# A change to a kernel

A Trainium2 kernel in raw Bass. Each change is traced through the code before it is run; then its result is given, and at the end why.

## The inputs

From the reference program:

~~~python
D_MODEL = 1024
BATCH = 1
SEQ = 512
DEPTH = 1
EPS = 1e-6
CHUNK = 128
SSD_INNER = D_MODEL
SSD_HEADDIM = 64
SSD_HEADS = SSD_INNER // SSD_HEADDIM
SSD_GROUPS = 2
SSD_STATE = 128
SSD_CONV = 4
SSD_CONV_DIM = SSD_INNER + 2 * SSD_GROUPS * SSD_STATE
LRU_WIDTH = D_MODEL
LRU_BLOCKS = 4
LRU_BLOCK = LRU_WIDTH // LRU_BLOCKS
LRU_CONV = 4
LRU_C = 8.0
RET_HEADS = 4
RET_QK_DIM = D_MODEL // (2 * RET_HEADS)
RET_V_DIM = D_MODEL // RET_HEADS
RET_WIDTH = RET_HEADS * RET_V_DIM
ROPE_BASE = 10000.0
FFN_DIM = 3 * D_MODEL
FFN_CONV = 3
N_BRANCHES = 3
IN_SPLITS = (SSD_INNER, SSD_CONV_DIM, SSD_HEADS, LRU_WIDTH, LRU_WIDTH,
             RET_HEADS * RET_QK_DIM, RET_HEADS * RET_QK_DIM, RET_WIDTH, RET_WIDTH,
             N_BRANCHES * D_MODEL)
IN_PROJ_DIM = sum(IN_SPLITS)
DEPTH_2 = 2
N_A_LAYERS = DEPTH_2 // 2
N_B_LAYERS = DEPTH_2 - N_A_LAYERS
D_FF = 2816
FFN_HALF = 0.5
MEM_TOKENS = 256
MEM_HEADS = 4
MEM_HEAD_DIM = 64
MEM_WIDTH = MEM_HEADS * MEM_HEAD_DIM
def setup_inputs(seed=0):
    out = dict(first_inputs(seed))
    for name, value in second_inputs(seed + 1).items():
        if name != "x":
            out[name + "_2"] = value
    return out
def setup_inputs(seed=0):
    import zlib
    import numpy as np
    out = dict(_drawn_inputs(seed))
    spreads = {}
    factors = {'ssd_conv_b': 2.708,
     'ssd_norm': 3.94,
     'lru_b_a': 8.0,
     'lru_b_i': 8.0,
     'norm_ffn': 2.726,
     'ffn_conv_b': 3.8,
     'mem_norm_g_2': 8.0,
     'g_mem_q_2': 8.0,
     'g_mem_k_2': 8.0,
     'g_q_lora_2': 8.0,
     'g_q_nope_2': 8.0,
     'g_q_rope_2': 8.0,
     'kv_norm_g_2': 8.0,
     'g_ckv_2': 8.0,
     'g_k_nope_2': 8.0,
     'g_k_rope_2': 8.0}
    for name, (base, spread) in spreads.items():
        noise = np.random.default_rng([zlib.crc32(name.encode()), seed]).standard_normal(out[name].shape)
        drawn = base * np.exp(spread * noise) if base else spread * noise
        out[name] = __import__('jax').numpy.asarray(drawn.astype(out[name].dtype))
    for name, factor in factors.items():
        out[name] = (out[name] * factor).astype(out[name].dtype)
    return out
~~~

## The kernel

This version passes the check below. Parts that the changes do not touch are left out, as marked.

~~~python
from contextlib import ExitStack
import numpy as np
import concourse.bass as bass
from concourse import mybir
F32 = mybir.dt.float32
F32R = mybir.dt.float32r
I32 = mybir.dt.int32
ALU = mybir.AluOpType
ACT = mybir.ActivationFunctionType
AX = mybir.AxisListType
P = 128
S = 512
D = 1024
DT = D // P
CH = S // P
EPS = 1e-6
KB = 8
RAW, HL = 4, 2
BANKS = 4
AUX = 4
SSD_HEADS, SSD_P, SSD_GROUPS = 16, 64, 2
XBC = 12
LRU_BLOCKS, LRU_C = 4, 8.0
# ... lines 24 to 28 left out
CONV_T = 6
NEG = -1e30
WIDTH = [S - P * c for c in range(CH)]
OFF = [0, WIDTH[0], WIDTH[0] + WIDTH[1] + WIDTH[3], WIDTH[0] + WIDTH[1]]
CAUSAL = sum(WIDTH)
STAGES = [
    ("lru_x", 8, 8, 0), ("gate1", 8, 8, 0), ("lru", 12, 24, 8), ("xbc", 12, 12, 0), ("dt", 1, 1, 0),
# ... lines 36 to 54 left out
ST, PANELS = schedule()
# ... lines 56 to 123 left out
    def columns(self, u, which, e=None):
# ... lines 125 to 128 left out
class Steps:
    def __init__(self, sem):
        self.sem, self.n, self.reg = sem, 0, None
    def up(self, ins):
        ins.then_inc(self.sem, 1)
# ... lines 134 to 141 left out
def build(nc, A, out):
    with ExitStack() as ctx:
        def sb(stack, name, shape, dt=F32):
            return stack.enter_context(nc.sbuf_tensor(name, shape, dt))
        def sem(name):
            return ctx.enter_context(nc.semaphore(name))
        raw = sb(ctx, "raw", [P, RAW, KB * P])
        w_hi = sb(ctx, "w_hi", [P, HL, KB * P], F32R)
        w_lo = sb(ctx, "w_lo", [P, HL, KB * P], F32R)
# ... lines 151 to 154 left out
        tmp = sb(ctx, "tmp", [P, 4, S])
        cpad = sb(ctx, "cpad", [P, 2, S + 4])
        acc = sb(ctx, "acc", [P, S])
        rstd = sb(ctx, "rstd", [P, S])
# ... lines 159 to 163 left out
        with ExitStack() as one:
            with ExitStack() as r1:
                xb = sb(r1, "xb", [P, DT, S])
# ... lines 167 to 241 left out
        ps = ctx.enter_context(nc.psum_tensor("ps", [P, 8, S], F32))
        mem1_squares = [buf[:, j, MEM * e:MEM * e + MEM]
                        for buf in (stage, cpad[:, :, 4:]) for j in range(2) for e in range(2)]
        u_hi, u_lo = br_hi, br_lo
        half_rate, neg_rate, half_bias = small[:, 0:8], small[:, 64:72], (small[:, 48:56], small[:, 56:64])
        acs = acc[0:SSD_HEADS]
        dt_tok, acs_tok, tail, whole_chunk = (tok[:, k] for k in range(4))
        grown = [grown2[:, 0], grown2[:, 1], cpad[:, 0, 4:], cpad[:, 1, 4:]]
        states = [[tmp[:, 0], tmp[:, 1]], [tmp[:, 2], tmp[:, 3]], [spare[:, 0], spare[:, 1]]]
        x_squares = [tmp[:, k] for k in range(4)] + [stage[:, k] for k in range(2)] + [acc[:], spare[:, 0]]
        by_token = lambda ap: ap.rearrange("p a (b n) -> p (a b) n", n=MEM)
        mem1_hi, mem1_lo = by_token(h_hi[:, 4:8]), by_token(h_lo[:, 4:8])
        mem_k1, mem_v1 = (spare[:, j].rearrange("p (a n) -> p a n", n=MEM) for j in range(2))
        mem_vt1 = rstd[:].rearrange("p (a n) -> p a n", n=MEM)
        cq_hi, cq_lo = h_hi[:, 0:3], h_lo[:, 0:3]
        H2 = F2 - DT
        h2_hi, h2_lo = mid_hi[:, H2:], mid_lo[:, H2:]
        class Joined:
            def __init__(self, first, last):
                self.first, self.last = first, last
            def __getitem__(self, at):
                return self.first[:, at[1]] if at[1] < H2 else self.last[:, at[1] - H2]
        gain_loaded = sem("gain_loaded")
# ... lines 265 to 270 stand in the diff
        side_loaded = sem("side_loaded")
        out_stored = sem("out_stored")
        consts_ready = sem("consts_ready")
        hi_ready = sem("hi_ready")
        lo_ready = sem("lo_ready")
        lo_by_pool = sem("lo_by_pool")
        panel_done = sem("panel_done")
        drained = sem("drained")
        posted = sem("posted")
        conv_done = sem("conv_done")
        dve_step = sem("dve_step")
        acc_ready = sem("acc_ready")
        ss_done = sem("ss_done")
        rms_done = sem("rms_done")
        tile_squared = sem("tile_squared")
        h_ready = sem("h_ready")
        aux_done = sem("aux_done")
        aux_used = sem("aux_used")
        ms_ready = sem("ms_ready")
# ... lines 290 to 293 left out
        lru_gate = sem("lru_gate")
# ... lines 295 to 317 left out
        act_squared = sem("act_squared")
# ... lines 319 to 330 left out
        mem_att = [
            Attention(mem_sems, MEM_HEADS, 2, 0, 0, all_keys, MEM_D ** -0.5, True, probs, p_tok, (ps[:, 5], ps[:, 6]),
                      (ps[:, 7],), (ps[:, 4],), 1, 80, lambda t: (cat_hi[:, CONV_T + t], cat_lo[:, CONV_T + t])),
            Attention(mem_sems, MEM_HEADS, 2, MEM_HEADS * CH // 2, MEM_HEADS // 2, all_keys, MEM_D ** -0.5, True, mem_probs,
                      mem_p_tok, (ps[:, 2], ps[:, 3]), (ps[:, 1],), (ps[:, 0],), 1, 80,
# ... lines 336 to 339 left out
        mla_first = Attention(mla_sems, BESIDE, 1, 0, 0, causal_keys, QK_DIM ** -0.5, False, probs, p_tok,
                              (ps[:, 5], ps[:, 6]), (ps[:, 7],), (ps[:, 4],), 1, 144, lambda t: (h_hi[:, t], h_lo[:, t]))
        mla_rest = Attention(mla_sems, MLA_HEADS - BESIDE, 1, BESIDE * CH, BESIDE, causal_keys, QK_DIM ** -0.5, False, probs,
                             p_tok, (ps[:, 5], ps[:, 6], ps[:, 2], ps[:, 3]), (ps[:, 7], ps[:, 1]),
                             (ps[:, 0], ps[:, 4]), 2, 144, lambda t: (h_hi[:, BESIDE + t], h_lo[:, BESIDE + t]))
# ... lines 345 to 347 left out
        IDENT, ONES = mat["ident"], mat["ones"]
        eps_col = small[:, 160:161]
        whole = [(5, 0), (6, 0), (7, 0), (6, WIDTH[1])]
        def bank(t):
            return ps[:, t % BANKS]
        def vcol(name, c, i=None, step=0):
            return col(vec, VCOL[name] + c, i, step)
        CV = {"lru_x": 0, "xbc": 8, "f1_in": 20}
# ... lines 356 to 411 left out
        def _(pool):
# ... lines 413 to 428 left out
            pool.dma_start(tmp[:], A["ret_decay"]).then_inc(side_loaded, 16)
# ... lines 430 to 452 left out
        def _(pe):
# ... lines 454 to 467 left out
            def tile_part(n, t, hi, lo, part, parts, ktiles, i=None, nstep=0, tstep=0, ready=None, cols=S, more=None,
                          between=None):
                pe.wait_ge(lo_of(n), at(split_count(n), i, nstep))
                if part == 0:
                    bank_free(t, i, tstep)
                ks = range(part * KB, min(part * KB + KB, ktiles))
                for k in ks:
                    if between and k == between[0]:
                        between[1]()
                    if ready:
                        pe.wait_ge(ready[0], ready[1](k))
                    if more and more[1](k):
                        pe.wait_ge(more[0], more[1](k))
                    mm = three(bank(t)[:, 0:cols], *blocks(n, k - part * KB), hi[:, k], lo[:, k],
                               k == 0, k == ktiles - 1)
                mm.then_inc(panel_done, 1)
            def gemm(name, hi, lo, ready=None, ktiles=KB, groups=None, after_first=None, more=None,
                     between=None):
                st, parts = ST[name], -(-ktiles // KB)
                def body(i, o):
                    first = i is not None or o == 0
                    for b in range(4):
                        for part in range(parts):
                            start = first and b == 0
                            tile_part(st.n + (4 * o + b) * parts + part, st.t + 4 * o + b, hi, lo, part, parts, ktiles,
                                      i, 4 * parts, 4, ready if start else None, more=more if start else None,
                                      between=between if start else None)
                        if after_first and i is None and o == b == 0:
                            after_first()
                if groups is None:
                    repeat(pe, name, 4, body, peel=after_first is not None)
                for o in groups or ():
                    body(None, o)
            def h_tile(k):
                return hs[0] - DT + k + 1
            def norm_sum(ready, value, cols=S, tiles=DT):
                pe.wait_ge(ready, value)
                if aux[0]:
                    pe.wait_ge(aux_used, aux[0])
                nc.tensor.matmul(ps[:, AUX, 0:cols], ONES, acc[:, 0:cols], start=True, stop=True).then_inc(ss_done, 1)
                norms[0] += 1
                hs[0] += tiles
            def late_sum(two=False):
                late[0] += DT
                norm_sum(tile_squared, late[0], tiles=0)
                if two:
                    nc.tensor.matmul(ps[:, AUX + 1], ONES, spare[:, 0], start=True, stop=True).then_inc(ss_done, 1)
            def new_x(name):
                return posted, lambda k: ST[name].s + k + 1
            def aux_tile():
# ... lines 518 to 522 left out
                return ps[:, AUX + (aux[0] - 1) % 4]
            sum_at, spread_at = {}, {}
            def sums(*names):
                for name in names:
                    n, dst = NORM[name], aux_tile()
                    ones = mat["ones64"][:, 0:P:64] if n.heads == 2 else ONES[:, 0:1]
                    for j in range(n.tiles):
                        pe.wait_ge(act_squared if n.by_scalar else sq_ready, n.squared[j])
                    for c in range(n.cols // P):
                        for j in range(n.tiles):
                            mm = nc.tensor.matmul(dst[:, n.heads * c:n.heads * c + n.heads],
                                                  tmp[:, n.slots[j], P * c:P * c + P], ones,
# ... lines 535 to 553 left out
            def memory_sum(value):
                pe.wait_ge(acc_ready, value)
                nc.tensor.matmul(aux_tile()[:, 0:MEM], ONES, acc[:, 0:MEM], start=True, stop=True).then_inc(aux_done, 1)
            def memory_sum1():
                dst = aux_tile()
                for k in range(DT):
                    pe.wait_ge(mem_squared, k + 1)
                    mm = nc.tensor.matmul(dst[:, 0:MEM], ONES, mem1_squares[k], start=k == 0, stop=k == DT - 1)
# ... lines 562 to 575 left out
                if first and tile >= len(a.outs):
                    pe.wait_ge(a.pv_taken, a.t0 + tile - len(a.outs) + 1)
                mm = value(a.outs[tile % len(a.outs)], hd)
                if last:
                    mm.then_inc(a.pv_done, 1)
            def att_unit(a, score, value, u):
                pe.wait_ge(a.prob_ready, a.u0 + u + 1)
                if u >= len(a.turned):
                    pe.wait_ge(a.pt_copied, a.u0 + u - len(a.turned) + 1)
                dst, w = a.turned[u % len(a.turned)], a.width(u)
                for c in range(w // P):
                    for e in range(a.chunks):
                        o = P * (a.chunks * c + e)
                        mm = nc.tensor.transpose(dst[:, o:o + P], a.prob(u)[:, w * e + P * c:w * e + P * c + P], IDENT)
                mm.then_inc(a.pt_done, 1)
                if u + a.ahead < a.n:
                    att_scores(a, score, u + a.ahead)
                for hd in a.due(u, 0):
# ... lines 594 to 606 stand in the diff
            for b in range(LRU_BLOCKS):
                n, t = st.n + 3 * b, st.t + 6 * b
                pe.wait_ge(lo_of(n), split_count(n))
                pe.wait_ge(conv_done, conv0 + 2 * b + 2)
                for m in range(4):
                    bank_free(t + m)
                    for k in range(2):
                        mm = three(bank(t + m), *blocks(n, 2 * m + k), xb_hi[:, 2 * b + k], xb_lo[:, 2 * b + k],
                                   k == 0, k == 1)
                mm.then_inc(panel_done, 1)
                for j in range(2):
                    tile_part(n + 1 + j, t + 4 + j, h_hi, h_lo, 0, 1, KB)
            gemm("xbc", h_hi, h_lo)
            tile_part(ST["dt"].n, ST["dt"].t, h_hi, h_lo, 0, 1, KB)
            def br1_tiles(first, last):
                st = ST["br1"]
                for j in range(first, last):
                    tile_part(st.n + j, st.t + j, br_hi, br_lo, 0, 1, KB,
                              ready=(posted, lambda k: ST["lru"].s + k + 1) if j == 0 else None)
# ... lines 626 to 654 left out
            def gate_tile(j):
                tile_part(st.n + j, st.t + (j if j < 2 else 2 * j - 1), h_hi, h_lo, 0, 1, KB)
# ... lines 657 to 668 left out
            def spread(hd):
# ... lines 670 to 672 left out
                dst = ps[:, 4 + hd % 2]
# ... lines 674 to 684 left out
            def chunk_state(g, c, b):
# ... lines 686 to 689 left out
                nc.tensor.matmul(ps[:, b], b_tok[:, g, c], xw_tok[:, c, S * g:S * g + S], start=True, stop=True)\
                    .then_inc(state_done, 1)
            def y_carried(p):
# ... lines 693 to 696 left out
                for c in range(1, CH):
                    mm = nc.tensor.matmul(ps[:, 6, P * c:P * c + P], states[c - 1][g][:, P * (p % 4):P * (p % 4) + P],
# ... lines 699 to 720 left out
            gemm("z", h_hi, h_lo, groups=(0, 1))
            gemm("v", h_hi, h_lo, groups=[0])
            norm_sum(posted, ST["z"].s + 8)
            gemm("v", h_hi, h_lo, groups=[1])
            gemm("br0", br_hi, br_lo, (h_ready, h_tile))
            gemm("qk", h_hi, h_lo)
            for j in range(DT):
                tile_part(ST["g"].n + j, ST["g"].t + j, h_hi, h_lo, 0, 1, KB)
# ... lines 729 to 738 left out
            def ret_scores(hd):
                if hd:
                    pe.wait_ge(ret_masked, hd)
                for c in range(CH):
                    b, o = whole[c]
                    mm = nc.tensor.matmul(ps[:, b, o:o + WIDTH[c]], qk[:, 4 + hd, P * c:P * c + P], qk[:, hd, P * c:S],
# ... lines 745 to 747 left out
            for hd in range(RET_HEADS):
# ... lines 749 to 760 left out
                for j in range(2):
                    tile_part(st.n + 2 * hd + j, st.t + 4 * hd + 2 + j, h_hi, h_lo, 0, 1, KB)
                    if j == 0:
                        norm_sum(acc_ready, 1 + hd, tiles=0)
            gemm("br2", br_hi, br_lo, (posted, lambda k: ST["ret_y"].s + k + 1), groups=(0, 1))
            gemm("wo", mg_hi, mg_lo, (posted, lambda k: ST["br2"].s + k + 1))
            gemm("f1_in", h_hi, h_lo, new_x("wo"), after_first=late_sum)
            gemm("f1_out", mid1_hi, mid1_lo, (posted, lambda k: ST["f1_in"].s + k + 1), F1)
            def ffn(name, ready, two=False, h=(h_hi, h_lo), mid=(mid_hi, mid_lo)):
                gemm(name + "_in", *h, ready, after_first=lambda: late_sum(two))
# ... lines 771 to 794 left out
            def conv_part(st, j, ready=None):
                tile_part(st.n + j, st.t + j, h_hi, h_lo, 0, 1, KB, ready=ready)
# ... lines 797 to 800 left out
            for j in range(2):
                tile_part(ST["qm0"].n + j, ST["qm0"].t + j, h_hi, h_lo, 0, 1, KB)
# ... lines 803 to 806 left out
            for j in range(4):
                tile_part(ST["mem0"].n + j, ST["mem0"].t + j, mem_hi, mem_lo, 0, 1, KB, ready=(h_ready, h_tile), cols=MEM)
# ... lines 809 to 826 left out
            gemm("wo0", cat_hi, cat_lo, (posted, lambda k: ST["conv0"].s + min(k, CONV_T - 1) + 1),
                 between=(CONV_T, lambda: att_unit(mem_att[0], score, value, last)),
                 more=(mem_att[0].pv_taken, lambda k: k - CONV_T + 1 if k >= CONV_T else 0), groups=(0, 1))
            ffn("s0b", new_x("wo0"))
            gemm("s1a_in0", h_hi, h_lo, new_x("s0b_out"), after_first=late_sum)
            st = ST["ckv"]
            hs[0] += DT
            for j in range(3):
                tile_part(st.n + j, st.t + j, h2_hi, h2_lo, 0, 1, KB, ready=(h_ready, h_tile))
# ... lines 836 to 838 left out
            for j in range(5):
                tile_part(st.n + j, st.t + j, h_hi, h_lo, 0, 1, KB, ready=new_x("s1a_out") if j == 0 else None)
# ... lines 841 to 883 left out
            for j in range(4):
                tile_part(ST["mem1"].n + j, ST["mem1"].t + j, mem1_hi, mem1_lo, 0, 1, KB, ready=(h_ready, h_tile), cols=MEM)
# ... lines 886 to 926 left out
            gemm("wo1", h_hi, h_lo, (mla_rest.pv_taken, lambda k: min(max(k + 1, MLA_HEADS - 1), MLA_HEADS)),
                 more=(mem_att[1].pv_taken, lambda k: mem_att[1].t0 + k - MLA_HEADS + 1 if k >= MLA_HEADS else 0),
                 groups=(0, 1))
            ffn("s1b", new_x("wo1"), h=(h2_hi, h2_lo), mid=(Joined(mid_hi, h_hi), Joined(mid_lo, h_lo)))
        @block.scalar
        def _(act):
            norms, aux = [0], [0]
            def split(n, i=None, step=0):
                if n >= PANELS:
                    return
                r = n % RAW
                act.wait_ge(w_loaded[r], at(16 * (n // RAW + 1), i, 4 * step))
                if n >= HL:
                    act.wait_ge(panel_done, at(n - HL + 1, i, step))
                nc.scalar.activation(w_hi[:, n % HL], raw[:, r], ACT.Copy).then_inc(hi_ready, 1)
# ... lines 942 to 948 left out
            def gemm(name, dst, func=ACT.Copy, parts=1, groups=None):
                st = ST[name]
                def body(i, o):
                    for b in range(4):
                        for part in range(parts):
                            n = st.n + (4 * o + b) * parts + part
                            split(n + 1, i, 4 * parts)
                        drain(n, st.t + 4 * o + b, dst(4 * o + b, i), i, 4 * parts, 4, func)
                if groups is None:
                    repeat(act, name, 4, body)
                for o in groups or ():
                    body(None, o)
# ... lines 961 to 969 left out
            def root(dim=D, cols=S, dst=rstd):
                act.wait_ge(ss_done, norms[0] + 1)
                nc.scalar.activation(dst[:, 0:cols], ps[:, AUX, 0:cols], ACT.Sqrt, bias=eps_col, scale=1.0 / dim)\
                    .then_inc(rms_done, 1)
                norms[0] += 1
            def square(name, tile):
                n = NORM[name]
                nc.scalar.activation(tmp[:, n.slots[0], 0:n.cols], tile, ACT.Square).then_inc(act_squared, 1)
            def roots(*names):
                for name in names:
# ... lines 980 to 982 left out
                    nc.scalar.activation(small[:, n.stats], ps[:, AUX + (aux[0] - 1) % 4, 0:n.stats.stop - n.stats.start],
                                         ACT.Sqrt, bias=eps_col, scale=1.0 / n.dim).then_inc(small_rms, 1)
            def memory_root(r):
                aux[0] += 1
                act.wait_ge(aux_done, aux[0])
                nc.scalar.activation(r[:, 0:MEM], ps[:, AUX + (aux[0] - 1) % 4, 0:MEM], ACT.Sqrt, bias=eps_col,
# ... lines 989 to 995 left out
            def att_unit(a, u):
# ... lines 997 to 1000 left out
                for e in range(a.chunks):
                    ins = nc.scalar.activation(a.prob(u)[:, w * e:w * e + w], a.scores[u % a.ahead][:, w * e:w * e + w],
                                               ACT.Exp, bias=small[:, a.columns(u, 0, e)], scale=a.scale,
                                               accum_out=small[:, a.columns(u, 1, e)])
                ins.then_inc(a.exp_done, 1)
# ... lines 1006 to 1008 left out
                    for late in range(a.n - a.lag, a.n):
                        att_copy(a, late)
            split(0)
            for k in range(DT):
                act.wait_ge(x_loaded[k], 16)
                nc.scalar.activation(x_squares[k], x[:, k], ACT.Square).then_inc(act_squared, 1)
            split(1)
            split(2)
            act.wait_ge(consts_ready, 1)
            root()
            nc.scalar.activation(small[0:16, 8:9], vcol("ssd_a_log", 0)[0:16], ACT.Exp).then_inc(sp_exp, 1)
            act.wait_ge(sp_in, 1)
            nc.scalar.activation(small[:, 24:32], small[:, 24:32], ACT.Exp).then_inc(sp_exp, 1)
            for n in range(2, ST["lru_x"].panels):
                split(n + 1)
            st = ST["gate1"]
            for j in range(DT):
                split(st.n + j + 1)
                if j == 0:
# ... lines 1028 to 1038 stand in the diff
                        act.wait_ge(posted, st.s + 2 * b - 1 + m)
                    for g in range(2):
                        drain(n, t + 2 * m + g, tmp[:, m + 2 * g], func=ACT.Tanh, bias=half_bias[g][:, j:j + 1], scale=0.5)
                    act.wait_ge(drained, t + 2 * m + 1)
                    nc.scalar.activation((acc, rstd)[m][:], tmp[:, m], ACT.Exp, bias=neg_rate[:, j:j + 1],
# ... lines 1044 to 1057 stand in the diff
                act.wait_ge(conv_done, at(CV["xbc"] + c + 1, i, 4))
                tile = pick(xbc, c, i, 4)
                nc.scalar.activation(tile, tile, ACT.Silu).then_inc(act_done, 1)
            def xbc_body(i, o):
                for b in range(4):
                    c = 4 * o + b
                    split(st.n + c + 1, i, 4)
                    drain(st.n + c, st.t + c, pad_of(c, i), i, 4, 4)
                    if c >= 2:
                        silu(c - 2, i)
            repeat(act, "xbc", 4, xbc_body, peel=True)
            n, t = ST["dt"].n, ST["dt"].t
            split(n + 1)
            silu(XBC - 2)
            silu(XBC - 1)
            drain(n, t, decay[0:16, 0], func=ACT.Identity, rows=slice(0, 16), bias=vcol("ssd_dt_bias", 0)[0:16])
            act.wait_ge(sp_in, 2)
            nc.scalar.activation(decay[0:16, 1], decay[0:16, 1], ACT.Exp).then_inc(sp_exp, 1)
# ... lines 1076 to 1093 left out
            for hd in range(SSD_HEADS):
# ... lines 1095 to 1097 left out
                for c in range(CH):
                    ins = nc.scalar.activation(decay[:, hd % 4, P * c:P * c + P], ps[:, 4 + hd % 2, P * c:P * c + P], ACT.Relu,
                                               bias=acs_tok[:, 16 * c + hd:16 * c + hd + 1], scale=-1.0)
                ins.then_inc(fall_ready, 1)
# ... lines 1102 to 1106 left out
                nc.scalar.activation(grown[p % 4][rows, P:S], ps[rows, 4 + hd % 2, P:S], ACT.Exp).then_inc(grown_done, 1)
# ... lines 1108 to 1114 left out
            for o in range(2):
# ... lines 1116 to 1120 left out
                gemm("v", lambda c, i: pick(sgl, c, i, 4), groups=[o])
# ... lines 1122 to 1147 left out
            def gates(name, func, ready, first=None):
                st = ST[name]
                early = EARLY.get(name, 0)
                def body(i, o):
                    for pr in range(2):
# ... lines 1153 to 1158 left out
                        ready(2 * o + pr, i)
                        nc.scalar.activation(tmp[:, s % 2], tmp[:, s % 2], func).then_inc(act_done, 1)
# ... lines 1161 to 1218 left out
            for g in range(3):
# ... lines 1220 to 1228 left out
                if g == 1:
                    memory_root(rstd)
# ... lines 1231 to 1281 left out
        def _(dve):
# ... lines 1283 to 1285 left out
            def done(ins):
                steps.up(ins)
                dve.wait_ge(dve_step, steps.value())
            def split(n, i=None, step=0):
                if n >= PANELS or split_by_pool(n):
                    return
                dve.wait_ge(hi_ready, at(n + 1, i, step))
                v.tensor_tensor(w_lo[:, n % HL], raw[:, n % RAW], w_hi[:, n % HL].bitcast(F32), ALU.subtract)\
                    .then_inc(lo_ready, 1)
            def halves(hi, lo, src, sem=None):
                done(v.tensor_copy(hi, src))
                ins = v.tensor_tensor(lo, src, hi.bitcast(F32), ALU.subtract)
                if sem is None:
                    done(ins)
                else:
                    ins.then_inc(sem, 1)
            def drained_tile(t, i=None, step=0):
                dve.wait_ge(drained, at(t + 1, i, step))
            def x_gemm(name, post, nsteps, parts=1, groups=None):
# ... lines 1305 to 1313 left out
                if groups is None:
                    repeat(dve, name, 4, body, (steps, 4 * nsteps))
                for o in groups or ():
                    body(None, o)
            def gemm(name, post, nsteps, parts=1, groups=None, before=None):
                st = ST[name]
                def body(i, o):
                    for b in range(4):
                        for part in range(parts):
                            split(st.n + (4 * o + b) * parts + part + 1, i, 4 * parts)
                        if post:
                            drained_tile(st.t + 4 * o + b, i, 4)
                            post(4 * o + b, i)
                        if before:
                            before(4 * o + b)
                if groups is None:
                    repeat(dve, name, 4, body, (steps, 4 * nsteps))
                for o in groups or ():
                    body(None, o)
            def square_sum(src, final, cols=S, scratch=None):
                sq = (tmp[:, 3] if scratch is None else scratch)[:, 0:cols]
                done(v.tensor_tensor(sq, src, src, ALU.mult))
                ins = v.tensor_tensor(acc[:, 0:cols], acc[:, 0:cols], sq, ALU.add)
                if final is None:
                    done(ins)
                else:
                    ins.then_inc(final, 1)
            def clear_acc():
                done(v.memset(acc[:], 0.0))
            def reciprocal_root(cols=S, r=rstd):
# ... lines 1344 to 1346 left out
            def scaled(n, t, dst, i=None, step=0, scale=rstd[:]):
# ... lines 1348 to 1353 left out
            def normalise(src, gain, hi, lo, tiles=range(DT), cols=S, r=rstd):
                for k in tiles:
                    h = tmp[:, 2 + k % 2, 0:cols]
# ... lines 1357 to 1359 left out
            def convolve(dst, src, taps, weight, bias, c, i, step, final, first):
# ... lines 1361 to 1363 left out
                else:
                    done(v.tensor_scalar(dst, src[:, first:first + S], w[0], bias(c, i, step), ALU.mult, ALU.add))
                for k in range(1, taps):
                    ins = v.scalar_tensor_tensor(out=dst, in0=src[:, first + k:first + k + S], scalar=w[k], in1=dst,
                                                 op0=ALU.mult, op1=ALU.add)
                    if k < taps - 1 or final is None:
                        done(ins)
                    else:
                        ins.then_inc(final, 1)
            def log1p_twice(n, z, w):
                done(v.tensor_scalar(z, n, 2.0, None, ALU.add))
# ... lines 1375 to 1379 left out
                for k in range(7, 0, -1):
                    done(v.scalar_tensor_tensor(out=n, in0=n, scalar=coef[k], in1=w, op0=ALU.add, op1=ALU.mult))
                done(v.scalar_tensor_tensor(out=n, in0=n, scalar=1.0, in1=z, op0=ALU.add, op1=ALU.mult))
# ... lines 1383 to 1385 left out
            def aux_tile():
                aux[0] += 1
                dve.wait_ge(aux_done, aux[0])
                return ps[:, AUX + (aux[0] - 1) % 4]
            def squares(name, *tiles):
                n = NORM[name]
                for j, tile in enumerate(tiles):
                    v.tensor_tensor(tmp[:, n.slots[j], 0:n.cols], tile, tile, ALU.mult).then_inc(sq_ready, 1)
# ... lines 1394 to 1399 left out
            def small_norm(name, tiles, gains):
                r = aux_tile()[:, 0:NORM[name].cols]
                for tile, gain in zip(tiles, gains):
                    ins = v.scalar_tensor_tensor(out=tile, in0=tile, scalar=gain, in1=r, op0=ALU.mult, op1=ALU.mult)
                ins.then_inc(aux_used, 1)
# ... lines 1405 to 1417 left out
            def att_unit(a, u):
# ... lines 1419 to 1423 left out
                for e in range(a.chunks):
                    prob = a.prob(u)[:, w * e:w * e + w]
                    ins = v.tensor_scalar(prob, prob, small[:, a.columns(u, 2, e)], None, ALU.mult)
                ins.then_inc(a.prob_ready, 1)
# ... lines 1428 to 1433 left out
            def residual(scale, name, gain, base=None, to=(h_hi, h_lo), old=None):
                st = ST[name]
                def post(c, i):
# ... lines 1437 to 1442 left out
                    ins = v.scalar_tensor_tensor(out=xt, in0=src, scalar=scale, in1=xt if base is None else base[:, c],
                                                 op0=ALU.mult, op1=ALU.add)
                    if gain is None:
                        ins.then_inc(posted, 1)
                        return
                    done(ins)
                    times_gain(pick(to[0], c, i, 4), pick(to[1], c, i, 4), xt, gain(c, i), posted)
                    square_sum(xt, tile_squared)
                return post
            v.memset(cpad[:, :, 0:4], 0.0)
            v.memset(eps_col, EPS)
            split(0)
            dve.wait_ge(gain_loaded, 16)
            for k in range(DT):
                dve.wait_ge(x_loaded[k], 16)
                times_gain(u_hi[:, k], u_lo[:, k], x[:, k], vcol("norm_mix", k), u_ready)
            split(1)
            dve.wait_ge(ones_loaded, 16)
            dve.wait_ge(const_loaded, 32)
            v.tensor_copy(ident_r[:], mat["ident"])
            v.tensor_copy(neg_r[:], mat["neg_lower"]).then_inc(consts_ready, 1)
            lam, neg, z, w = (small[:, o:o + 8] for o in (16, 24, 32, 40))
# ... lines 1465 to 1470 stand in the diff
            def lru_taps(c):
                src, dst = drained_to[c], xb[:, c]
                w = [vcol("lru_conv_w", 8 * k + c) for k in range(4)]
                done(v.tensor_scalar(dst, src, w[3], vcol("lru_conv_b", c), ALU.mult, ALU.add))
                for back in range(1, 4):
                    later = dst[:, back:]
                    done(v.scalar_tensor_tensor(out=later, in0=src[:, 0:S - back], scalar=w[3 - back], in1=later,
                                                op0=ALU.mult, op1=ALU.add))
            def lru_halves(c):
                halves(xb_hi[:, c], xb_lo[:, c], xb[:, c], conv_done)
            def mix_tile(k):
                normalise(x, lambda k: vcol("norm_mix", k), h_hi, h_lo, (k,))
            for c in range(DT):
                scaled(st.n + c, st.t + c, drained_to[c])
                if c < 4:
# ... lines 1486 to 1493 stand in the diff
                    dve.wait_ge(drained, st.t + c - 3)
                    lru_taps(c - 4)
            st = ST["gate1"]
            for j in range(DT):
                if j < 5:
                    lru_halves(3 + j)
                if j < DT - 1:
                    split(st.n + j + 2)
                if j < 4:
                    dve.wait_ge(drained, ST["lru_x"].t + 5 + j)
                    lru_taps(4 + j)
            dve.wait_ge(sp_exp, 2)
            log1p_twice(neg, z, w)
            done(v.scalar_tensor_tensor(out=neg, in0=lam, scalar=0.0, in1=neg, op0=ALU.max, op1=ALU.add))
            for g, name in enumerate(("lru_b_a", "lru_b_i")):
                v.tensor_scalar(half_bias[g], vec[:, VCOL[name]:VCOL[name] + 8], 0.5, None, ALU.mult)
# ... lines 1510 to 1543 stand in the diff
                         lambda c, i, s: vcol("ssd_conv_b", c, i, s), c, i, 4, conv_done, 1)
            gemm("xbc", ssd_in, 3)
            split(ST["dt"].n + 1)
            raw_dt, neg = decay[0:16, 0], decay[0:16, 1]
            drained_tile(ST["dt"].t)
            minus_abs(neg, raw_dt)
            dve.wait_ge(sp_exp, 3)
            log1p_twice(neg, decay[0:16, 2], decay[0:16, 3])
            done(v.scalar_tensor_tensor(out=dt_rows[:, 0], in0=raw_dt, scalar=0.0, in1=neg, op0=ALU.max, op1=ALU.add))
            done(v.tensor_scalar(dt_rows[:, 1], dt_rows[:, 0], small[0:16, 9:10], None, ALU.mult))
            for c in range(CH):
                ins = v.tensor_tensor_scan(acs[:, P * c:P * c + P], ONES[0:16, 0:1].to_broadcast([16, P]),
                                           dt_rows[:, 1, P * c:P * c + P], 0.0, ALU.mult, ALU.add)
            ins.then_inc(acs_ready, 1)
            def br1_tiles(first, last):
                st = ST["br1"]
                for c in range(first, last):
                    split(st.n + c + 1)
# ... lines 1562 to 1584 left out
            for j in range(DT):
                src = aux_tile()
                for c in range(CH):
                    ins = v.tensor_tensor(by_head(xs_tok[:, c, P * j:P * j + P]), by_head(src[:, P * c:P * c + P]),
                                          per_head(dt_tok[:, 16 * c + 2 * j:16 * c + 2 * j + 2]), ALU.mult)
                ins.then_inc(aux_used, 1)
                if j == 0:
                    halves(acs_hi[:], acs_lo[:], acs[:], acs_ready)
            def weigh(g):
# ... lines 1594 to 1596 left out
                for c in range(CH - 1):
                    ins = v.tensor_tensor(by_head(xw_tok[:, c, S * g:S * g + S]), by_head(xs_tok[:, c, S * g:S * g + S]),
                                          per_head(tail[:, 16 * c + 8 * g:16 * c + 8 * g + 8]), ALU.mult)
                ins.then_inc(weighed, 1)
            def carry(g, c, b):
                dve.wait_ge(state_done, (CH - 1) * g + c + 1)
                if c == 0:
                    v.tensor_copy(states[0][g], ps[:, b]).then_inc(state_taken, 1)
# ... lines 1605 to 1608 left out
                v.tensor_tensor(states[c][g], states[c][g], ps[:, b], ALU.add).then_inc(state_taken, 1)
            def pair_in(p):
# ... lines 1611 to 1613 left out
                done(v.tensor_tensor(late, late, ps[:, 6, P:S], ALU.mult))
                drained_tile(st.t + (2 + 2 * p if p < DT - 2 else DT + p))
                done(v.scalar_tensor_tensor(out=y, in0=y, scalar=vcol("ssd_d", p), in1=stage[:, (st.s + p) % 2],
                                            op0=ALU.mult, op1=ALU.add))
                v.tensor_tensor(y[:, P:S], y[:, P:S], late, ALU.add).then_inc(posted, 1)
# ... lines 1619 to 1642 left out
            def next_branch(name, split_out=False, gate=lambda c, i: pick(sg, c, i, 4)):
                def post(c, i):
                    part, m = tmp[:, 2 + c % 2], pick(x, c, i, 4)
                    done(v.tensor_tensor(part, gate(c, i), stage[:, (ST[name].s + c) % 2], ALU.mult))
                    ins = v.tensor_tensor(m, m, part, ALU.add)
                    if split_out:
                        done(ins)
                        halves(pick(mg_hi, c, i, 4), pick(mg_lo, c, i, 4), m, posted)
                    else:
                        ins.then_inc(posted, 1)
                return post
            gemm("z", gate_z, 2)
            gemm("v", None, 0, groups=[0])
            reciprocal_root()
            gemm("v", None, 0, groups=[1], before=lambda c: normalise(
# ... lines 1658 to 1662 left out
            for j in range(DT):
# ... lines 1664 to 1669 left out
                v.tensor_tensor(q, q, turned, ALU.add).then_inc(aux_used, 1)
# ... lines 1671 to 1673 left out
            def mask(hd):
# ... lines 1675 to 1677 left out
                for c in range(CH):
                    b, o = whole[c]
                    ins = v.tensor_tensor(scores[:, hd % 2, OFF[c]:OFF[c] + WIDTH[c]], ps[:, b, o:o + WIDTH[c]],
                                          tmp[:, hd, 0:WIDTH[c]], ALU.mult)
                ins.then_inc(ret_masked, 1)
            mask(0)
            for hd in range(RET_HEADS):
# ... lines 1685 to 1694 left out
                for j in range(2):
                    k = 2 * hd + j
                    y = spare[:, j]
                    done(v.tensor_tensor(y, stage[:, (st.s + k) % 2], rstd[:], ALU.mult))
                    done(v.tensor_tensor(y, y, sgl[:, k], ALU.mult))
                    halves(br_hi[:, k], br_lo[:, k], y, posted)
            gemm("br2", next_branch("br2", True, lambda c, i: qk[:, c // 2 + 4 * (c % 2)]), 3, groups=(0, 1))
            clear_acc()
            x_gemm("wo", residual(1.0, "wo", lambda c, i: vcol("norm_ffn", c, i, 4), x_in), 3, groups=(0, 1))
            def two_halves(name, first_half, mid, first=None, scale=rstd[:], behind=None):
                st = ST[name]
                early = EARLY.get(name, 0)
                def body(i, o):
                    for pr in range(2):
                        n, t, s = st.n + 4 * o + 2 * pr, st.t + 4 * o + 2 * pr, st.s + 2 * o + pr
                        c, g = 2 * o + pr, tmp[:, s % 2]
# ... lines 1711 to 1736 left out
            def unnormed(c, i):
                xt, z, final, gain = pick(x, c, i, 4), tmp[:, 2], vcol("norm_final", c, i, 4), gain2(0, 0)(c, i)
                done(v.tensor_tensor(xt, xt, stage[:, (ST["f1_out"].s + c) % 2], ALU.add))
# ... lines 1740 to 1743 left out
                v.tensor_tensor(spare[:, 0], spare[:, 0], z, ALU.add).then_inc(tile_squared, 1)
# ... lines 1745 to 1747 left out
            def two_roots():
                both = spare[:, 1]
                dve.wait_ge(ss_done, norms[0] + 2)
                done(v.tensor_scalar(both, ps[:, AUX], EPS / D, EPS * EPS, ALU.mult, ALU.add))
                v.scalar_tensor_tensor(out=both, in0=ps[:, AUX + 1], scalar=1.0 / D, in1=both, op0=ALU.mult, op1=ALU.add)\
# ... lines 1753 to 1758 left out
            def last_normed(c, i):
                xt = pick(x, c, i, 4)
                done(v.scalar_tensor_tensor(out=xt, in0=xt, scalar=vcol("norm_final", c, i, 4), in1=rstd[:],
                                            op0=ALU.mult, op1=ALU.mult))
            def swiglu(name, first=None, scale=rstd[:], behind=None, cut=None):
# ... lines 1764 to 1770 left out
            def ffn(name, gain, first=reciprocal_root, scale=rstd[:], behind=None, cut=None, old=None):
# ... lines 1772 to 1780 left out
            def memory_rms(r):
                aux[0] += 1
                dve.wait_ge(mem_rms, 1 if r is not rstd else 2)
                v.reciprocal(r[:, 0:MEM], r[:, 0:MEM]).then_inc(aux_used, 1)
                dve.wait_ge(aux_used, aux[0])
            def memory_input(l, mem, r, hi, lo, tiles):
                for k in tiles:
                    h = acc[:, MEM * (k % 2):MEM * (k % 2) + MEM]
# ... lines 1789 to 1799 left out
            gc, conv = tmp[:, 0], tmp[:, 1]
# ... lines 1801 to 1897 left out
            memory_rms(rstd)
            split(ST["ukv"].n + 3)
            def turn(tile):
# ... lines 1901 to 1903 left out
                v.tensor_tensor(tile, tile, turned, ALU.add).then_inc(aux_used, 1)
# ... lines 1905 to 1913 left out
            for g in range(5):
                if g < 4:
                    memory_input(1, mem_x1, rstd, mem1_hi, mem1_lo, range(2 * g, 2 * g + 2))
# ... lines 1917 to 1927 left out
            def rotary_table(k, quarter):
                done(v.tensor_scalar(turns, angle, 1.0 / (2 * np.pi), quarter, ALU.mult, ALU.add))
                done(v.tensor_scalar(turns, turns, magic, magic, ALU.add, ALU.subtract))
                done(v.scalar_tensor_tensor(out=part, in0=turns, scalar=-c1, in1=angle, op0=ALU.mult, op1=ALU.add))
                done(v.scalar_tensor_tensor(out=part, in0=turns, scalar=-c2, in1=part, op0=ALU.mult, op1=ALU.add))
                done(v.scalar_tensor_tensor(out=part, in0=turns, scalar=-c3, in1=part, op0=ALU.mult, op1=ALU.add))
                done(v.tensor_scalar(part, part, quarter * 2 * np.pi, 3.1415925, ALU.add, ALU.min))
                ins = v.tensor_scalar(rope2[:, k], part, -3.1415925, None, ALU.max)
                if k:
                    ins.then_inc(sin_in, 1)
                else:
                    done(ins)
# ... lines 1940 to 1958 left out
            x_gemm("wo1", residual(1.0, "wo1", gain2(1, 2), to=(h2_hi, h2_lo)), 3, groups=(0, 1))
            ffn("s1b", None, cut=H2 // 2)
def panels_of(w, ktiles=KB):
    k, n = w.shape
    parts = -(-ktiles // KB)
    full = np.zeros((parts * KB * P, n), np.float32)
    full[:k] = w
    return full.reshape(parts, KB, P, n // P, P).transpose(3, 0, 2, 1, 4).reshape(-1, P, KB * P)
def blocks_of(mats):
    out = np.zeros((1, P, KB, P), np.float32)
    for j, m in enumerate(mats):
        out[0, :, j] = m
    return out.reshape(1, P, KB * P)
def wide(w, to=P):
    return np.concatenate([w, np.zeros((w.shape[0], to - w.shape[1]), np.float32)], 1)
def interleave(a, b):
    return np.stack([a, b], 1).reshape(-1, P, KB * P)
def weight_stream(I):
    w = I["w_in"][0]
    names = [("z", 1024), ("xbc", 1536), ("dt", 16), ("lru_y", 1024), ("lru_x", 1024), ("qk", 1024), ("v", 1024), ("g", 1024),
# ... lines 1979 to 1984 left out
    lru = []
    for b in range(LRU_BLOCKS):
        lru.append(blocks_of([blk(m[0, b], k, c) for c in range(2) for m in (I["lru_w_a"], I["lru_w_i"]) for k in range(2)]))
        lru.append(lru_y[2 * b:2 * b + 2])
# ... lines 1989 to 1994 left out
    conv = np.stack([gc, xt, gb], 1).reshape(-1, P, KB * P)
# ... lines 1996 to 2004 left out
    stream = [panels_of(part["lru_x"]), panels_of(part["gate1"]), *lru, panels_of(part["xbc"]), panels_of(wide(part["dt"])),
# ... lines 2006 to 2042 left out
    I = {k: np.asarray(a) for k, a in inputs.items()}
# ... lines 2044 to 2047 left out
        I[name] = np.concatenate([I[name].reshape(-1), np.zeros(P - SSD_HEADS, np.float32)])
    for name in ("g_mem_q_2", "g_mem_k_2", "g_q_rope_2", "g_k_rope_2"):
        I[name] = np.repeat(I[name].reshape(-1, 1, 64), 2, 1)
# ... lines 2051 to 2063 left out
~~~

## The check

Each version is built for the chip and then run in the instruction-level simulator with its race detector on. The run must end, and the outputs must be finite and agree with the reference within bounds. A version can fail by a data race, a semaphore race, a deadlock, NaN or inf, wrong values, a read of memory that it has not written, or a refusal by the build. The simulator fills memory that was never written with NaN and refuses most reads of bytes that still belong to an earlier tile.

## Change 1, to the kernel above

~~~diff
--- before.py
+++ after.py
@@ -265,6 +265,7 @@
         ones_loaded = sem("ones_loaded")
         const_loaded = sem("const_loaded")
         u_ready = sem("u_ready")
+        squares_summed = sem("squares_summed")
         x_loaded = [sem(f"x_loaded{k}") for k in range(DT)]
         w_loaded = [sem(f"w_loaded{r}") for r in range(RAW)]
         x_again = [sem(f"x_again{k}") for k in range(DT)]
@@ -594,13 +595,14 @@
                     att_value(a, value, hd)
             def first_sum():
                 pe.wait_ge(ones_loaded, 16)
-                for k in range(DT):
-                    pe.wait_ge(act_squared, k + 1)
-                    mm = nc.tensor.matmul(ps[:, AUX], ONES, x_squares[k], start=k == 0, stop=k == DT - 1)
-                mm.then_inc(ss_done, 1)
+                pe.wait_ge(squares_summed, 1)
+                nc.tensor.matmul(ps[:, AUX], ONES, x_squares[0], start=True, stop=True).then_inc(ss_done, 1)
                 norms[0] += 1
                 hs[0] += DT
-            gemm("lru_x", u_hi, u_lo, (u_ready, lambda k: k + 1), groups=(0, 1), after_first=first_sum)
+            st = ST["lru_x"]
+            for j in range(DT):
+                tile_part(st.n + j, st.t + j, u_hi, u_lo, 0, 1, KB, ready=(u_ready, lambda k: k + 1) if j == 0 else None,
+                          between=(4, first_sum) if j == 2 else None)
             gemm("gate1", h_hi, h_lo, (h_ready, h_tile))
             st, conv0 = ST["lru"], 0
             pe.wait_ge(const_loaded, 32)
@@ -1028,11 +1030,12 @@
                     act.wait_ge(drained, st.t)
                 drain(st.n + j, st.t + j, sg[:, j], func=ACT.Sigmoid)
             st = ST["lru"]
+            split(st.n + 1)
             act.wait_ge(conv_done, DT)
             act.wait_ge(lam_ready, 1)
             for b in range(LRU_BLOCKS):
                 n, t = st.n + 3 * b, st.t + 6 * b
-                split(n + 1)
+                split(n + 2)
                 for m in range(2):
                     j = 2 * b + m
                     if b:
@@ -1044,14 +1047,14 @@
                                          scale=neg_rate[:, j:j + 1])
                     nc.scalar.activation(tmp[:, m], tmp[:, m], ACT.Tanh, bias=half_rate[:, j:j + 1],
                                          scale=half_rate[:, j:j + 1]).then_inc(lru_gate, 1)
-                split(n + 2)
+                split(n + 3)
                 for m in range(2):
                     act.wait_ge(lru_gate, 4 * b + m + 1)
                     nc.scalar.activation(spare[:, m], tmp[:, m], ACT.Sqrt, scale=0.25).then_inc(lru_gate, 1)
                 for j in range(2):
-                    if j:
-                        split(n + 3)
                     drain(n + 1 + j, t + 4 + j, stage_slot(st.s + 2 * b + j), func=ACT.Gelu_apprx_tanh)
+                if b + 1 < LRU_BLOCKS:
+                    split(n + 4)
             st = ST["xbc"]
             pad_of = to_pad("xbc")
             def silu(c, i=None):
@@ -1465,6 +1468,12 @@
             done(v.tensor_scalar(lam, vec[:, VCOL["lru_lambda"]:VCOL["lru_lambda"] + 8], -1.0, None, ALU.mult))
             minus_abs(neg, lam)
             split(2)
+            for k in range(1, DT):
+                dve.wait_ge(act_squared, k + 1)
+                ins = v.tensor_tensor(x_squares[0], x_squares[0], x_squares[k], ALU.add)
+                if k < DT - 1:
+                    done(ins)
+            ins.then_inc(squares_summed, 1)
             reciprocal_root()
             st = ST["lru_x"]
             drained_to = [acc[:], cpad[:, 0, 4:], cpad[:, 1, 4:], stage[:, 0], stage[:, 1], spare[:, 0], spare[:, 1], tmp[:, 0]]
@@ -1486,8 +1495,8 @@
                     mix_tile(2 * c)
                 elif c > 4:
                     lru_halves(c - 5)
-                if c:
-                    split(st.n + c + 2)
+                if c != 3:
+                    split(st.n + c + (3 if c < 3 else 2))
                 if c < 4:
                     mix_tile(2 * c + 1)
                 else:
@@ -1510,34 +1519,31 @@
             v.tensor_scalar(half_rate, neg, LRU_C / 4, None, ALU.mult)
             v.tensor_scalar(neg_rate, neg, -LRU_C / 2, None, ALU.mult).then_inc(lam_ready, 1)
             done(v.tensor_scalar(small[0:16, 9:10], small[0:16, 8:9], -1.0, None, ALU.mult))
-            st = ST["lru"]
+            st, fall = ST["lru"], xb
+            split(st.n + 1)
             for b in range(LRU_BLOCKS):
                 n, t = st.n + 3 * b, st.t + 6 * b
-                if b == 0:
-                    split(n + 1)
+                split(n + 2)
                 for m in range(2):
                     j = 2 * b + m
-                    u = tmp[:, 2 + m]
+                    q, u = (acc, rstd)[m][:], tmp[:, 2 + m]
                     dve.wait_ge(lru_gate, 4 * b + 1 + m)
-                    v.scalar_tensor_tensor(out=u, in0=u, scalar=1.0, in1=xb[:, j], op0=ALU.add, op1=ALU.mult)
-                    if m == 0:
-                        split(n + 2)
+                    done(v.scalar_tensor_tensor(out=u, in0=u, scalar=1.0, in1=xb[:, j], op0=ALU.add, op1=ALU.mult))
+                    done(v.scalar_tensor_tensor(out=fall[:, j], in0=q, scalar=1.0, in1=tmp[:, m], op0=ALU.add, op1=ALU.mult))
+                    done(v.tensor_scalar(fall[:, j], fall[:, j], -1.0, 1.0, ALU.mult, ALU.add))
+                split(n + 3)
                 for m in range(2):
                     j = 2 * b + m
                     q, u, root_t = (acc, rstd)[m][:], tmp[:, 2 + m], spare[:, m]
                     dve.wait_ge(lru_gate, 4 * b + 3 + m)
                     done(v.scalar_tensor_tensor(out=root_t, in0=q, scalar=1.0, in1=root_t, op0=ALU.add, op1=ALU.mult))
                     done(v.tensor_tensor(u, u, root_t, ALU.mult))
-                    done(v.scalar_tensor_tensor(out=q, in0=q, scalar=1.0, in1=tmp[:, m], op0=ALU.add, op1=ALU.mult))
-                    done(v.tensor_scalar(q, q, -1.0, 1.0, ALU.mult, ALU.add))
-                    if m == 0:
-                        split(n + 3)
-                    done(v.tensor_tensor_scan(root_t, q, u, 0.0, ALU.mult, ALU.add))
+                    done(v.tensor_tensor_scan(root_t, fall[:, j], u, 0.0, ALU.mult, ALU.add))
                     drained_tile(t + 4 + m)
                     done(v.tensor_tensor(root_t, root_t, stage[:, (st.s + j) % 2], ALU.mult))
                     halves(br_hi[:, j], br_lo[:, j], root_t, posted)
-                if b + 1 < LRU_BLOCKS:
-                    split(n + 4)
+                    if m == 0 and b + 1 < LRU_BLOCKS:
+                        split(n + 4)
             def ssd_in(c, i):
                 convolve(pick(xbc, c, i, 4), cpad[:, (CV["xbc"] + c) % 2], 4,
                          lambda k, c, i, s: vcol("ssd_conv_w", XBC * k + c, i, s),
~~~

### Trace

1. Hunks in order.
- A semaphore `squares_summed` is added.
- PE: `first_sum` becomes one matmul of `x_squares[0]` into bank 4. The `lru_x` gemm becomes eight `tile_part` calls, with `first_sum` at k==4 of tile 2.
- ACT, lru: `split(st.n+1)` moves ahead of the loop. The splits in block b become n+2, n+3, n+4.
- DVE: seven adds into `x_squares[0]` (tmp[:,0]) follow `split(2)`.
- DVE, lru_x: the split condition becomes `c != 3`, with offset 3 for c<3 and 2 otherwise.
- DVE, lru: the decay goes to `fall = xb`, computed before the sqrt gate. `split` calls move, and u gets a `done`.

2. Adds. For k=1 the wait is `act_squared` 2, which also covers square 0, because ScalarE is strict FIFO. For k=7 the wait is 8. Each add for k=1..6 is closed by `done`, so the next read of tmp[:,0] follows its write. The k=7 add carries only `squares_summed`, attached after the loop to that same `ins`. PE waits `squares_summed` 1. The operands are fp32 SBUF tiles of [128,512], all starting at partition 0, so they are legal for VectorE. ONES against an fp32 tile is the form `norm_sum` already uses. The sum is the same eight terms.

3. Are the square buffers overwritten early? `drained_to` reuses acc, stage, spare and tmp[:,0], and `mix_tile` uses tmp[:,2:4]. The chain is last add → `squares_summed` → PE matmul → `ss_done` → ACT `root` → `rms_done`. The body of `reciprocal_root` is left out, but its result rstd comes from that root, and the DVE writes come after it. PE's read of tmp[:,0] also precedes `ss_done`.

4. Does the mid-tile wait of PE deadlock? Tile 2 at k=4 needs the DVE sums. DVE first needs `split(2)`, hence `hi_ready` 3, hence ACT `split(2)`, which waits `panel_done` 1. Tile 0 is complete by then, needing only panel 0 and `u_ready`. ACT issues `split(1)` and `split(2)` before `consts_ready` and `root`. DVE increments `consts_ready` before the sums. Tile 1 needs panel 1, split earlier on both engines. No cycle exists.

5. The inserted matmul starts a group in bank 4 while tile 2's group is open in bank 2. A first matmul clears bits only in its own bank, so the partial sum of bank 2 survives. `norms[0]` and `hs[0]` rise before gate1, and `h_tile` then yields 1..8 as before.

6. Panels and tiles: the old groups (0,1) gave tiles 0..7 with `ready` only on tile 0. The new loop matches.

7. DVE splits in lru_x, with st.n=0.
- New order: c=0→3, 1→4, 2→5, 4→6, 5→7, 6→8, 7→9. No panel is skipped or repeated.
- c=0: ACT `split(3)` needs `panel_done` 2, and it comes after `root` and `sp_in` 1, whose producer is expected in the `minus_abs` part ahead of the sums (body left out; its order is unchanged).
- c=2: ACT `split(5)` needs panels 0..3. Bank 3 is unused before, and lo(3) is done at c=0.
- c=4: ACT `split(6)` needs panel 4 done. Bank 0 was drained at c=0, and lo(4) was done at c=1.
- c=7: ACT `split(9)` needs panels 0..7, and `scaled` has already met panel 7.
The earlier issue waits on nothing that DVE still owes.

8. ACT splits in lru. Gate1 ends with `split(lru.n)`. `split(lru.n+1)` needs `panel_done` lru.n, which the last gate1 drain already met. Block b, base n:
- `split(n+2)` needs panel n. PE needs lo(n), `conv_done` 2b+2 ≤ 8, and banks freed by the previous block's tiles, which ACT has drained. For b=0, DVE did lo(n) at gate1 j=6.
- `split(n+3)` needs panel n+1. Its lo came from the DVE preloop split or from the previous block's n+4, and tile t+4 reuses the bank drained in the m=0 pass.
- `split(n+4)` needs panel n+2, which the second Gelu drain has just met.
Block 3 ends at n+3 = xbc.n, and xbc then starts from +1.

9. DVE side: preloop n+1, then n+2, n+3, and n+4 after m=0 for b<3. The next block's base+1 is that n+4, so the order is unbroken. Could `split(n+4)` hold DVE while ACT waits for a post? ACT reaches its `split(n+4)` after two stage drains. The slot wait inside `stage_slot` is left out, but two slots alternate, so tile 2b+1 can only need tile 2b-1, posted in the previous block. For m=1, ACT's wait `posted` st.s+2b comes in the next block, after its `split(n+4)`. DVE then proceeds. No cycle.

10. `fall[:, j]` overwrites xb[:, j]. Its readers are `lru_halves`, whose lo instruction increments only `conv_done`, and the u instruction. ACT waits `conv_done` DT before any gate, and DVE waits `lru_gate` before writing, so that read is ordered. The u instruction now has a `done` between. PE reads xb_hi and xb_lo, not xb.

11. Is q ready at gate 4b+1+m? ACT issues Exp into (acc, rstd)[m], then Tanh into tmp[:,m] with `lru_gate`. The increment belongs to Tanh only. The Trainium skill's TensorE page calls ACT's queue strict FIFO, though that alone is issue order. The passing DVE code gives a closer comparison: u reads tmp[:,2+m], whose drain (tile t+2m+1) lies beyond ACT's wait of `drained` t+2m+1, also under the later Tanh's increment. The new q read has the same shape. For b=2, m=0, Exp and Tanh give gate 9 and DVE waits 9. tmp[:,m] is Tanh's own output.

12. Does ACT overwrite q or tmp too soon? The next block waits `posted` st.s+2b-1+m, and each post follows all reads of that m. ACT's Sqrt reads tmp[:,m] and DVE now only reads it too, so there is no conflict. spare[:,m] keeps its order.

13. Arithmetic: the old root used q before q was replaced. The new one leaves q intact, and fall = 1-(q+1)·tmp feeds the scan as q did. u uses xb[:, j] before its overwrite, and each j touches only its own tile. Same values.

14. xb lives longer now, up to the last scan. Whatever reuses the r1 region is left out. The printed xbc convolutions are on DVE after that scan and its `done`. A hidden loader cannot be judged from these lines.

15. Nothing found leads to a failure. The riskiest access is the DVE read of q after only Tanh's increment. The line that closes it is `.then_inc(lru_gate, 1)` on the Tanh behind Exp in ACT's order, the shape u already relies on. The forecast is a pass, with the unseen reuse of xb's bytes as the remaining doubt.

Verdict before the run: it passes the check (chance of passing: 86 in 100).

### Result

The version passed the check. It also gave the right result on a Trainium2 chip.

## Why change 1 passed

A near version failed with a data race:

~~~text
RaceCondition: Single-core race (core 0)
WRITE(xb) without proper synchronization with prior op READ(xb) which is DVE instruction #150, but this WRITE is only synchronized with DVE instructions through #147.
Prior Instruction I-14341 : DVE TensorScalarPtr wait:S[lru_gate]>=1 out=[dt.float32@tmp_set+1024:[[2048, 128], [1, 512]]] in=[dt.float32@tmp_set+1024:[[2048, 128], [1, 512]], 1, dt.float32@xb_set:[[4096, 128], [1, 512]]] op0=AluOpType.add reverse0=False op1=AluOpType.mult reverse1=False apply_transpose=False is_tensor_scalar_addr=False is_scalar_tensor_tensor=True is_tensor_tensor_scan=False negate_second_output=False 
[cut]
~~~

From that version to this one:

~~~diff
--- before.py
+++ after.py
@@ -1529,5 +1529,5 @@
                     q, u = (acc, rstd)[m][:], tmp[:, 2 + m]
                     dve.wait_ge(lru_gate, 4 * b + 1 + m)
-                    v.scalar_tensor_tensor(out=u, in0=u, scalar=1.0, in1=xb[:, j], op0=ALU.add, op1=ALU.mult)
+                    done(v.scalar_tensor_tensor(out=u, in0=u, scalar=1.0, in1=xb[:, j], op0=ALU.add, op1=ALU.mult))
                     done(v.scalar_tensor_tensor(out=fall[:, j], in0=q, scalar=1.0, in1=tmp[:, m], op0=ALU.add, op1=ALU.mult))
                     done(v.tensor_scalar(fall[:, j], fall[:, j], -1.0, 1.0, ALU.mult, ALU.add))
~~~

The easiest place to break is the new reuse of `xb`. The change sets `fall = xb`. For each j, DVE first reads `in1=xb[:, j]` to form u, and the very next instruction writes `out=fall[:, j]`, the same bytes. Both run on one engine, and the checker does not take DVE issue order as an order between them. `done(...)` around the u instruction increments `dve_step` and waits for it, so the read has completed before the write is issued.

The near version differs only in that `done`. Its message names the prior op as the READ(xb): DVE #150, with `wait:S[lru_gate]>=1`, output `tmp_set+1024` (`tmp[:, 2]`) and input `xb_set` at offset 0. That is u for b=0, m=0. The write was synchronised with DVE only through #147. The writing instruction is cut off; it is likely the first `fall[:, 0]` write. The ordering rule comes from the message. The Trainium skill's VectorE page warns only that the DRAIN does not make a same-engine read-after-write safe; it does not state this write-after-read case. The near version on a chip is not run.

The old code never wrote `xb` here: it put the decay in q, behind `done` on the q reader. The q and `tmp[:, m]` reads are covered by `lru_gate` on Tanh.

The trace in hindsight. The forecast was right. Step 10 decided it: "The u instruction now has a `done` between." Step 15 ranked the q read as riskiest instead, but the near run shows the `xb` overwrite is what breaks.
Step 9, "ACT's wait `posted` st.s+2b comes in the next block": with b the current block, the next block's m=1 wait is st.s+2b+2. No cycle follows either way.
Step 10, "Its readers are `lru_halves` ... and the u instruction": `lru_taps` also reads `xb`, in place through `later`, each closed by `done`.
The pass settles for the checker the q read of step 11. Steps 3, 7, 9 and 14 leaned on left-out bodies: `reciprocal_root`, the `sp_in` producer, `stage_slot` and the later use of the bytes of `xb`.

To carry over. When a result is moved into a buffer that the preceding VectorE instruction still reads, check that a semaphore wait that covers that reader, here `done`, or an explicit drain, stands before the first write, even though both run on the same engine.
